# A change to a kernel

A Trainium2 kernel in raw Bass. Each change is traced through the code before it is run; then its result is given, and at the end why.

## The inputs

From the reference program:

~~~python
D_MODEL = 1024
BATCH = 1
SEQ = 512
DEPTH = 2
GRID_W = 64
CTX_LEN = 256
N_EVEN = (DEPTH + 1) // 2
N_ODD = DEPTH // 2
EPS = 1e-6
NA_HEADS = 8
NA_HEAD_DIM = 64
D_A = NA_HEADS * NA_HEAD_DIM
NA_WIN_H_MAX = 8
NA_WIN_W = 16
D_B = 512
CONV_WIDTH = 31
D_IN_AB = 3 * D_A + 2 * D_B
ML_HEADS = 8
ML_QK_DIM = 64
ML_V_DIM = 128
D_CQK = ML_HEADS * ML_QK_DIM
D_CV = ML_HEADS * ML_V_DIM
ML_SHORT_CONV = 5
ML_CHUNK = 128
D_IN_C = 2 * D_CQK + 2 * D_CV + 4 * ML_HEADS
ROPE_BASE = 10000.0
D_FF = ((math.ceil(8 * D_MODEL / 3) + 255) // 256) * 256
kernel_name = 'hybrid_na_conformer_mlstm_dit_block'
_drawn_inputs = setup_inputs
def setup_inputs(seed: int = 0) -> dict:
    key = jax.random.key(seed)
    ks = iter(jax.random.split(key, 40))
    nrm = lambda shape, s: jax.random.normal(next(ks), shape, jnp.float32) * s
    D = D_MODEL
    inp = {}
    inp['x'] = nrm((BATCH, SEQ, D), 1.0)
    inp['c'] = nrm((BATCH, D), 1.0)
    inp['ctx'] = nrm((BATCH, CTX_LEN, D), 1.0)
    inp['c_ctx'] = nrm((D,), 1.0)
    inp['ada_w'] = nrm((DEPTH, D, 6 * D), 0.5 * D ** -0.5)
    inp['ada_b'] = nrm((DEPTH, 6 * D), 0.02)
    inp['norm_mix_g'] = 1.0 + nrm((DEPTH, D), 0.02)
    inp['norm_ffn_g'] = 1.0 + nrm((DEPTH, D), 0.02)
    inp['ffn_w_gate'] = nrm((DEPTH, D, D_FF), D ** -0.5)
    inp['ffn_w_up'] = nrm((DEPTH, D, D_FF), D ** -0.5)
    inp['ffn_w_down'] = nrm((DEPTH, D_FF, D), D_FF ** -0.5)
    inp['ab_w_in'] = nrm((N_EVEN, D, D_IN_AB), D ** -0.5)
    inp['na_q_norm_g'] = 1.0 + nrm((N_EVEN, NA_HEAD_DIM), 0.02)
    inp['na_k_norm_g'] = 1.0 + nrm((N_EVEN, NA_HEAD_DIM), 0.02)
    inp['na_rpb'] = nrm((N_EVEN, NA_HEADS, 2 * NA_WIN_H_MAX - 1, 2 * NA_WIN_W - 1), 0.1)
    inp['conv_w'] = nrm((N_EVEN, CONV_WIDTH, D_B), CONV_WIDTH ** -0.5)
    inp['conv_b'] = nrm((N_EVEN, D_B), 0.02)
    inp['conv_ln_g'] = 1.0 + nrm((N_EVEN, D_B), 0.02)
    inp['conv_ln_b'] = nrm((N_EVEN, D_B), 0.02)
    inp['ab_w_out'] = nrm((N_EVEN, D_A + D_B, D), (D_A + D_B) ** -0.5)
    inp['ml_w_in'] = nrm((N_ODD, D, D_IN_C), D ** -0.5)
    inp['ml_conv_w'] = nrm((N_ODD, ML_SHORT_CONV, 2 * D_CQK), ML_SHORT_CONV ** -0.5)
    inp['ml_conv_b'] = nrm((N_ODD, 2 * D_CQK), 0.02)
    inp['ml_gate_b'] = jnp.concatenate([nrm((N_ODD, 2 * ML_HEADS), 0.1),
                                        3.0 + nrm((N_ODD, 2 * ML_HEADS), 0.5)], axis=-1)
    inp['ml_norm_g'] = 1.0 + nrm((N_ODD, D_CV), 0.02)
    inp['ml_w_out'] = nrm((N_ODD, D_CV, D), D_CV ** -0.5)
    return inp
def setup_inputs(seed=0):
    import zlib
    import numpy as np
    out = dict(_drawn_inputs(seed))
    spreads = {}
    factors = {'norm_mix_g': 8.0,
     'norm_ffn_g': 6.523,
     'na_q_norm_g': 8.0,
     'na_k_norm_g': 8.0,
     'na_rpb': 8.0,
     'conv_b': 8.0,
     'conv_ln_g': 24.254,
     'conv_ln_b': 25.829,
     'ml_conv_b': 64.0,
     'ml_norm_g': 64.0}
    for name, (base, spread) in spreads.items():
        noise = np.random.default_rng([zlib.crc32(name.encode()), seed]).standard_normal(out[name].shape)
        drawn = base * np.exp(spread * noise) if base else spread * noise
        out[name] = __import__('jax').numpy.asarray(drawn.astype(out[name].dtype))
    for name, factor in factors.items():
        out[name] = (out[name] * factor).astype(out[name].dtype)
    return out
~~~

## The kernel

This version passes the check below. Parts that the changes do not touch are left out, as marked.

~~~python
import concourse.bass as bass
from concourse import mybir
from contextlib import ExitStack
import numpy as np
D = 1024
KT = D // 128
LAT, CTX = 512, 256
T = LAT + CTX
F = 2816
FT = F // 128
GD_END = 24
GROUPS = ((0, 6), (6, 6), (12, 6), (18, 4))
PLAIN = 2
# ... lines 14 to 27 left out
R_F0 = R_O0 + 8
# ... lines 29 to 44 left out
for _name, _n in (("ident", 128), ("flip", 128), ("upto", 128), ("from", 128), ("pair", 128), ("ones", 128),
                  ("rot", 128), ("fold", 2), ("cos", LAT), ("sin", LAT)):
# ... lines 47 to 61 left out
AB_P = {x: p for p, x in enumerate(AB)}
AB_ROWS = tuple(R_V + hp if kind == "V" else R_AB + 4 * hp + "qkug".index(kind) for kind, hp in AB)
# ... lines 64 to 70 stand in the diff
def ended(s):
    return PRE + s // 3 if 0 <= s < 30 and s % 3 == 2 else None
# ... lines 73 to 92 left out
def program(nc, A, out):
# ... lines 94 to 96 left out
    with ctx:
        def sb(name, shape, dt=f32):
            return ctx.enter_context(nc.sbuf_tensor(name, shape, dt))
        def sem(name):
            return ctx.enter_context(nc.semaphore(name))
        X = sb("X", [128, KT, T])
        with nc.sbuf_tensor("h_early", [128, 2, KT * T], f32) as h_early:
            pass
        h_hi, h_lo = sb("h_hi", [128, KT, T], f32r), sb("h_lo", [128, KT, T], f32r)
        with nc.sbuf_tensor("c_early", [128, 2, KT * T], f32) as c_early:
            pass
        c_hi, c_lo = sb("c_hi", [128, KT, T], f32r), sb("c_lo", [128, KT, T], f32r)
        raw = sb("raw", [128, 2, 1024])
        with nc.sbuf_tensor("w_early", [128, 2, 2048], f32) as w_early:
            pass
        w_hi, w_lo = sb("w_hi", [128, 2, KT, 128], f32r), sb("w_lo", [128, 2, KT, 128], f32r)
        adaw = sb("adaw", [128, 2, 1024])
        small = sb("small", [128, NSM])
# ... lines 115 to 120 stand in the diff
        SUM_AT = 8 * HALF + 1408
        with nc.sbuf_tensor("scr", [128, NSCR], f32) as scr:
            pass
        sb("scr_low", [128, SUM_AT - 1408])
        slot4 = sb("slot4", [128, 2, 4, 128], f32r)
        sb("scr_mid", [128, 384])
        tw = sb("h_sums", [128, 2, 2, 4, HALF], f32r)
        sb("scr_top", [128, NSCR - SUM_AT - 16 * HALF])
        PS = ctx.enter_context(nc.psum_tensor("PS", [128, 8, 512], f32))
# ... lines 130 to 134 left out
        def cn(name):
            return const[:, CN[name][0]:CN[name][1]]
        def sm(name, i, n=1):
            return small[:, SM[name][0] + i:SM[name][0] + i + n]
        ident, flip, ones = cn("ident"), cn("flip"), cn("ones")
        Xf = X[:, :, :].rearrange("p k t -> p (k t)")
        def carve(base, at, *shape):
            n = int(np.prod(shape))
            v = base[:, at:at + n]
            if len(shape) == 2:
                v = v.rearrange("p (a b) -> p a b", a=shape[0])
            if len(shape) == 3:
                v = v.rearrange("p (a b c) -> p a b c", a=shape[0], b=shape[1])
            if len(shape) == 4:
                v = v.rearrange("p (a b c d) -> p a b c d", a=shape[0], b=shape[1], c=shape[2])
            return v, at + n
        ring, at = carve(scr, 0, 2, T)
        ring0 = adaw[:, :, :].rearrange("p a n -> p (a n)")[:, 0:2 * T].rearrange("p (a n) -> p a n", a=2)
        nacc, at = carve(scr, 9216, T)
        nrs, at = carve(scr, at, T)
        assert at <= NSCR
        sg, at = carve(scr, 0, T)
        ftmp, at = carve(scr, at, T)
        p1s, at = carve(scr, at, HALF)
        u2s, at = carve(scr, at, HALF)
        u3s, at = carve(scr, at, HALF)
        u4s, at = carve(scr, at, HALF)
        slot4_raw, at = carve(scr, at, 1024)
        adr_f, at = carve(scr, at, 384)
        assert at == SUM_AT
        tw_raw, at = carve(scr, at, 2, 2, 4 * HALF)
# ... lines 166 to 180 left out
        def chunk(q, c):
            return (raw, adaw)[q % 2][:, c]
# ... lines 183 to 192 left out
        SPAN = LAT + CTX + 30
        glu0, at = carve(Xf, 0, SPAN + 30)
# ... lines 195 to 201 stand in the diff
        c_up, c_dn = c_early[:, 0, 4 * T:8 * T], c_early[:, 1, 4 * T:8 * T]
        convy012, at = carve(c_dn, 0, 3, SPAN)
        dg, at = carve(c_dn, at, 2, 2, 128)
        assert at <= 4 * T
        bx1, at = carve(c_up, 0, 448 + 512 + 448)
        sgm, at = carve(c_up, at, T)
        convy3, _ = carve(c_up, 4 * T - SPAN, SPAN)
        assert at <= 4 * T - SPAN
        convy = [convy012[:, 0], convy012[:, 1], convy012[:, 2], convy3]
        Vt, at = carve(scr, 0, 7, 512)
        bx0, at = carve(scr, at, 448 + 512 + 448)
        bx = (bx0, bx1)
        qBs, at = carve(scr, at, 2, T)
        kBs, at = carve(scr, at, 2, T)
        Pb, at = carve(scr, at, 2, 2, 512)
        PTs, at = carve(scr, at, 2, 512)
        atmp, at = carve(scr, at, 16)
        assert at <= NSCR, at
        BX = (0, 448, 960)
# ... lines 221 to 226 stand in the diff
        m_up, m_dn = c_early[:, 0], c_early[:, 1]
        vaug_0, at = carve(m_up, 0, 2, NC, 129)
        Sst_0, at = carve(m_up, at, 2, 6, 129)
        kw, at = carve(m_up, at, 2, NC, 128)
        vt_0, at = carve(m_up, at, T)
        qs, at = carve(m_up, at, LAT)
        assert at <= KT * T
        qpad, at = carve(m_dn, 0, LAT + 4)
        kpad, at = carve(m_dn, at, LAT + CTX + 8)
        ks, at = carve(m_dn, at, LAT + 4 + CTX)
        vt_1, at = carve(m_dn, at, T)
        assert at <= KT * T
        og = m_dn.rearrange("p (k t) -> p k t", k=KT)[:, :, 0:LAT]
        vaug_1, at = carve(scr, 0, 2, NC, 129)
        Sst_1, at = carve(scr, at, 2, 6, 129)
        Eb, at = carve(scr, at, LAT)
        Pm, at = carve(scr, at, 2, LAT)
        qi, at = carve(scr, at, 2, LAT)
        kqm, at = carve(scr, at, LAT)
        ib, at = carve(scr, at, LAT)
        rsel, at = carve(scr, at, LAT)
        rs_r, ones_r = c_lo[0:112, 6:8, 512:768], c_hi[0:112, 7, 536:664]
        nsp, pickm = scr[0:112, 9824:10080], scr[0:112, 10080:10128]
        mt, at = carve(scr, at, LAT)
        otmp, at = carve(scr, at, 2, LAT)
        sqd = [m_dn[:, 768 * (4 + c // 2) + 512 + 128 * (c % 2):768 * (4 + c // 2) + 640 + 128 * (c % 2)] for c in range(CH)]
        nga, at = carve(scr, at, 96)
# ... lines 254 to 256 left out
        gT, at = carve(adf, 0, T)
        ab0, at = carve(adf, at, 2 * NC, 8)
        lf, at = carve(adf, at, 2 * NC, 8)
        bb, at = carve(adf, at, 2, 96)
        ga, at = carve(adf, at, 96)
        gm8, at = carve(adf, at, 130)
        be8, at = carve(adf, at, 130)
        m8, at = carve(adf, at, 132)
        mB, at = carve(adf, at, 96)
        rcol, at = carve(adf, at, 96)
        ge, _ = carve(scr, 10752, 3, 96)
        gx, _ = carve(scr, 11040, 96)
        dcomb, at = carve(adf, at, 2, 6)
        den, at = carve(adf, at, 2, CH)
        ssq, at = carve(adf, at, 2, CH)
# ... lines 272 to 275 left out
        eps, qg8 = sb("eps", [128, 1]), sb("qg8", [128, 1])
        wg_raw = scr[:, 6656:6912]
        wg_hi, wg_lo = (v[:, 6, 0:256].rearrange("p (k n) -> p k n", k=KT) for v in (c_hi, c_lo))
        s_raw = [sem("raw0_loaded"), sem("raw1_loaded")]
        s_hi, s_lo, s_gemm = sem("w_hi_ready"), sem("w_lo_ready"), sem("product_done")
        s_gf = [sem("psum0_free"), sem("psum1_free")]
        s_small, s_x, s_const = sem("small_loaded"), sem("x_loaded"), sem("const_loaded")
        s_trig = sem("trig_loaded")
# ... lines 284 to 289 stand in the diff
        s_sn, s_g0, s_u0, s_u1 = sem("partial_copied"), sem("gate0_summed"), sem("up0_summed"), sem("up1_summed")
        s_u2, s_u3, s_u4, s_g1s = sem("sum2_ready"), sem("sum3_ready"), sem("sum4_ready"), sem("gate1_summed")
# ... lines 292 to 295 left out
        s_sT, s_adm, s_mod, s_amod = sem("cond_ready"), sem("ada_product_done"), sem("mod_ready"), sem("amod_ready")
        s_sz, s_adr, s_ads = sem("cond_zeroed"), sem("ada_rows_copied"), sem("ada_sums_done")
# ... lines 298 to 311 left out
        s_lns, s_lnp, s_lna, s_lnd, s_cat = sem("ln_stat_done"), sem("ln_act"), sem("ln_rstd"), sem("ln_step"), sem("cat_ready")
# ... lines 313 to 332 left out
        def slot_free(engine, q, b):
# ... lines 334 to 338 left out
            elif b < 4:
                engine.wait_ge(s_gemm, R_F0 + 2 * PLAIN + 8 * g - (b < 2))
            else:
                engine.wait_ge(s_adm, 48 + 16 * g)
        @block.sync
        def _(sp):
            trig = CN["cos"][0]
            sp.dma_start(small[:], A["small"]).then_inc(s_small, 16)
            for i in range(4):
                sp.dma_start(X[:, 2 * i:2 * i + 2], A["xT"][:, 2 * i:2 * i + 2]).then_inc(s_xp[i], 16)
            sp.dma_start(const[:, 0:trig], A["const"][:, 0:trig]).then_inc(s_const, 16)
            for i in range(4):
                for c in range(2):
                    src = A["ada"][8 * c + 2 * i:8 * c + 2 * i + 2].rearrange("a p n -> p a n")
                    sp.dma_start(ada_w0[i][:, 2 * c:2 * c + 2], src).then_inc(s_ada0[i], 16)
                if i == 0:
                    for r in range(2):
                        sp.dma_start(raw[:, r], A["w"][AB_ROWS[r]]).then_inc(s_raw[r], 16)
            sp.dma_start(const[:, trig:NCN], A["const"][:, trig:NCN]).then_inc(s_trig, 16)
# ... lines 358 to 364 stand in the diff
                    sp.wait_ge(s_lo, r + (j - 1))
                    sp.dma_start(raw[:, j], src).then_inc(s_raw[j], 16)
            R = R_F0 + 2 * PLAIN
            for g in range(len(GROUPS)):
                for q in range(FIRST[g], PAIRS[g]):
                    for c in range(2):
                        if q == FIRST[g]:
                            sp.wait_ge(s_lo, R - 1 + c)
                        elif q == 1:
                            sp.wait_ge(s_adm, 48)
                        elif q == FIRST[g] + 1:
                            sp.wait_ge(s_adm, 48 + 16 * g)
                        else:
                            sp.wait_ge(s_bl, 7 * (q - 1))
                        sp.dma_start(chunk(q, c), A["w"][R + 2 * q + c]).then_inc(s_pw[q % 2][c], 16)
                for o in range(8):
                    if o < 2:
                        sp.wait_ge(s_bl, 7 * (PAIRS[g] - 1))
                    else:
                        sp.wait_ge(s_lo, R + o - 1)
                    sp.dma_start(raw[:, o % 2], A["w"][R + 2 * PAIRS[g] + o]).then_inc(s_raw[o % 2], 16)
                R += 8
            with sp.Fori(R_ML // 2, NP // 2) as i:
                r = sp.snap(2 * i)
                for j in range(2):
                    src = A["w"][bass.ds(sp.snap(r + (j + NR - NP)), 1)].rearrange("a p n -> p (a n)")
                    sp.wait_ge(s_lo, r + (j - 1))
                    sp.dma_start(raw[:, j], src).then_inc(s_raw[j], 16)
        @block.gpsimd
        def _(pool):
# ... lines 395 to 457 left out
        def split_hi(act, half, j, first=False):
            act.wait_ge(s_raw[j], 16 * half + 16)
            if not first:
                act.wait_ge(s_gemm, 2 * half + (j - 1))
            nc.scalar.activation(w_hi[:, j], raw[:, j].rearrange("p (k n) -> p k n", k=KT), ACT.Copy).then_inc(s_hi, 1)
        def split_lo(dve, half, j):
            dve.wait_ge(s_hi, 2 * half + (j + 1))
            nc.vector.tensor_tensor(w_lo[:, j], raw[:, j].rearrange("p (k n) -> p k n", k=KT),
                                    w_hi[:, j].bitcast(f32), ALU.subtract).then_inc(s_lo, 1)
        def block_hi(act, q, b):
# ... lines 468 to 472 left out
            nc.scalar.activation(SLOTS[BLOCK_SLOT[b]][0], block_raw(q, b), ACT.Copy).then_inc(s_bh, 1)
# ... lines 474 to 477 left out
        def product(pe, half, j, m_hi, m_lo, cols, k_tiles=KT, hidden=None, mark=None):
            pe.wait_ge(s_lo, 2 * half + (j + 1))
# ... lines 480 to 491 left out
            last.then_inc(s_gemm, 1)
# ... lines 493 to 501 left out
        def evicting(engine, p):
            engine.wait_ge(s_gemm, p + 1)
            if p >= 2:
# ... lines 505 to 511 stand in the diff
            engine.wait_ge(s_gf[i % 2], (R_ML + i) // 2 + 1)
# ... lines 513 to 537 left out
        def tmp(n, U, h=None):
# ... lines 539 to 549 left out
        def _(act):
            def ada_load(a):
                if a >= 18:
                    act.wait_ge(s_adm, a - 1)
                act.dma_start(adaw[:, a % 2], A["ada"][a]).then_inc(s_adl[a % 2], 16)
# ... lines 555 to 576 left out
            def ffn_first():
                R, half = R_F0, R_F0 // 2 + 1
                sums = [0]
                def sum_hi(i):
# ... lines 581 to 584 left out
                    nc.scalar.activation(SUMS[i][0], SUM_RAW[i], ACT.Copy).then_inc(s_th[i], 1)
                def gate_silu(half):
                    act.wait_ge(s_gemm, 2 * half + 1)
                    act.wait_ge(s_gf[1], half)
                    nc.scalar.activation(sg, G[0][:, 0:T], ACT.Silu).then_inc(s_gf[0], 1)
                def hidden_hi(f):
                    nc.scalar.activation(c_hi[:, f], ftmp, ACT.Copy).then_inc(s_hhi, 1)
# ... lines 592 to 600 left out
                def ada_next(r, i0=0, i1=4):
                    act.wait_ge(s_adm, 48 + 4 * r)
                    for i in range(i0, i1):
                        act.dma_start(adaf[i], A["ada"][48 + 4 * r + i]).then_inc(s_adf[i], 16)
                def ada_copy(r):
                    act.wait_ge(s_adm, 52 + 4 * r)
                    nc.scalar.activation(adr_f[:, 0:128], PS[:, 4, 0:128], ACT.Copy).then_inc(s_adr, 1)
# ... lines 608 to 620 left out
                for g, (f0, nf) in enumerate(GROUPS):
                    for q in range(FIRST[g], PAIRS[g]):
# ... lines 623 to 628 left out
                        nc.scalar.activation(p1s, partial(0), ACT.Copy).then_inc(s_sn, 1)
# ... lines 630 to 653 left out
                    if g == 3:
                        nc.scalar.preload_act_table_set(LOG_EXP)
                        act.dma_start(wg_raw, A["gate_w"]).then_inc(s_gw, 16)
                        act.dma_start(gb[0:32], A["gate_b"].rearrange("(n o) -> n o", o=1)).then_inc(s_gw, 16)
                    for o in range(8):
                        if g < 3 and o in (2, 4, 6):
                            ada_next(4 * g + o // 2)
                        if g == 3 and o == 4:
                            act.wait_ge(s_gw, 32)
                            nc.scalar.activation(wg_hi.rearrange("p k n -> p (k n)"), wg_raw, ACT.Copy).then_inc(s_wgh, 1)
# ... lines 664 to 675 left out
            def ffn():
                R = R_F1
                def hidden(half, i):
                    act.wait_ge(s_gemm, 2 * half + 1)
# ... lines 680 to 683 left out
                    nc.scalar.activation(c_hi[:, bass.ds(i, 1), 0:LAT].rearrange("p a n -> p (a n)"),
                                         ftmp[:, 0:LAT], ACT.Copy).then_inc(s_hhi, 1)
                for g, (f0, nf) in enumerate(GROUPS):
# ... lines 687 to 694 left out
                    with act.Fori(0, 4 - last) as i:
# ... lines 696 to 701 left out
            def out_proj(layer):
                R = R_O0 if layer == 0 else R_O1
                w = 1 + 2 * layer
                nc.scalar.preload_act_table_set(LOG_EXP)
                for o in range(8):
                    if o:
                        split_hi(act, (R + o + 1) // 2, (R + o + 1) % 2)
                    if o == 7:
# ... lines 710 to 716 stand in the diff
            act.wait_ge(s_small, 16)
            act.wait_ge(s_sz, 1)
            nc.scalar.activation(sT[:, :, 0:2], sm("c", 0, 16).rearrange("p (k s) -> p k s", s=2), ACT.Silu).then_inc(s_sT, 1)
# ... lines 720 to 725 left out
            for n in range(4):
                act.wait_ge(s_adm, 4 * n + 4)
                if n >= 2:
                    act.wait_ge(s_ads, n - 1)
                nc.scalar.activation(adr_0[:, n % 2], PS[:, 6 + n % 2, 0:128], ACT.Copy).then_inc(s_adr, 1)
# ... lines 731 to 733 left out
                act.wait_ge(s_mod, n + 1)
# ... lines 735 to 738 left out
            def v_out(i):
# ... lines 740 to 750 left out
                nc.scalar.activation(vT[:, LAT:T], g[:, LAT:T], ACT.Copy).then_inc(s_gf[p % 2], 1)
            def q_out(p, hp):
# ... lines 753 to 758 left out
                nc.scalar.activation(qB[:, LAT:T], g[:, LAT:T], ACT.Copy).then_inc(s_gf[p % 2], 1)
            def k_out(p, hp):
# ... lines 761 to 769 left out
                nc.scalar.activation(kB[:, LAT:T], g[:, LAT:T], ACT.Copy).then_inc(s_gf[p % 2], 1)
# ... lines 771 to 781 left out
            def g_out(p, hp):
# ... lines 783 to 785 left out
                nc.scalar.activation(sgm, ab_dst(p), ACT.Copy).then_inc(s_gf[p % 2], 1)
# ... lines 787 to 809 left out
            def probs_out(U):
# ... lines 811 to 814 left out
                nc.scalar.activation(PTs[:, :, 0:cols], PS[:, 6:8, 0:cols], ACT.Copy).then_inc(s_PT, 1)
            def attn_hi(U):
                act.wait_ge(s_O, U + 1)
                dst, src = attn_views(c_hi, U)
                nc.scalar.activation(dst, src, ACT.Copy).then_inc(s_ahi, 1)
# ... lines 820 to 822 left out
            def ada_rows_out(r):
# ... lines 824 to 830 stand in the diff
            split_next(3)
# ... lines 832 to 851 left out
            for U in range(NU):
# ... lines 853 to 856 left out
                if 1 <= U <= ADA_R:
# ... lines 858 to 860 left out
                if U + 1 < NU:
# ... lines 862 to 867 stand in the diff
                    if kind in ("q", "k"):
# ... lines 869 to 885 left out
                if U + 1 < ADA_R:
                    ada_round(U + 1)
                if U == 19:
# ... lines 889 to 892 left out
                    act.wait_ge(s_ads, 4 + ADA_R)
                    act.dma_start(X[:], A["xT"]).then_inc(s_x, 16)
                if U == 18:
                    act.wait_ge(s_lns, 2)
                    nc.scalar.activation(lnm, PSf[:, 0:T], ACT.Ln, scale=1.0 / 512, bias=eps[:]).then_inc(s_lna, 1)
                    act.wait_ge(s_lna, 1)
                    nc.scalar.activation(lnm, lnm, ACT.Exp, scale=-0.5).then_inc(s_lna, 1)
            nc.scalar.preload_act_table(ACT.Silu)
            for i in range(4):
# ... lines 902 to 904 left out
                nc.scalar.activation(lno[:, i % 2], lnt[:, i], ACT.Silu, scale=sm("ln_g", i), bias=sm("ln_b", i)).then_inc(s_lna, 1)
                act.wait_ge(s_lna, 2 * i + 3)
                nc.scalar.activation(c_hi[:, 4 + i], lno[:, i % 2], ACT.Copy).then_inc(s_lna, 1)
            out_proj(0)
# ... lines 909 to 915 stand in the diff
                split_hi(act, (R_ML + i) // 2, i % 2)
            def ml_out(i):
                act.wait_ge(s_gemm, R_ML + i + 1)
                src, hp, x = ml_psum(i), i // 4, i % 4
                if i >= 16:
                    nc.scalar.activation(og[:, i - 16], src, ACT.Copy).then_inc(s_gf[i % 2], 1)
                elif x == 0:
# ... lines 923 to 926 left out
                    nc.scalar.activation(qpad[:, 2:2 + LAT], src[:, 0:LAT], ACT.Copy).then_inc(s_gf[i % 2], 1)
                elif x == 1:
                    if hp:
                        act.wait_ge(s_mcv, 10 * hp)
                    nc.scalar.activation(kpad[:, 2:2 + LAT], src[:, 0:LAT], ACT.Copy)
                    nc.scalar.activation(kpad[:, LAT + 6:T + 6], src[:, LAT:T], ACT.Copy).then_inc(s_gf[i % 2], 1)
                else:
                    if hp:
                        act.wait_ge(s_vtp, 2 * hp + x - 3)
                    nc.scalar.activation(vt[x - 2], src, ACT.Copy).then_inc(s_gf[i % 2], 1)
# ... lines 937 to 983 left out
            def o_hi(o):
                act.wait_ge(s_otmp, o + 1)
                nc.scalar.activation(c_hi[:, o, 0:LAT], otmp[:, o % 2], ACT.Copy).then_inc(s_ohi, 1)
# ... lines 987 to 1071 left out
        def _(dve):
# ... lines 1073 to 1100 left out
            def mod_add(a, n, src):
                b = small[:, SM["ada_b"][0]:SM["ada_b"][1]]
                V.tensor_tensor(mod[:, a:a + n], src, b[:, a:a + n, None].to_broadcast([128, n, 2]), ALU.add)\
                    .then_inc(s_mod, 1)
# ... lines 1105 to 1108 left out
            def residual(half, j, o, gate, segs):
                dve.wait_ge(s_gemm, 2 * half + (j + 1))
# ... lines 1111 to 1116 left out
            def ffn_first():
# ... lines 1118 to 1126 left out
                def gated(half):
                    dve.wait_ge(s_gf[0], half + 1)
                    dve.wait_ge(s_gemm, 2 * half + 2)
# ... lines 1130 to 1152 left out
                def sums(q):
# ... lines 1154 to 1156 left out
                    if q in FIRST[1:]:
                        dve.wait_ge(s_adm, 48 + 16 * FIRST.index(q))
# ... lines 1159 to 1169 left out
                def up1(q):
# ... lines 1171 to 1174 left out
                    dve.wait_ge(s_hid, q + PLAIN)
# ... lines 1176 to 1188 left out
                def gated1(q):
                    dve.wait_ge(s_s1, q + 1)
                    dve.wait_ge(s_u1, q + 1)
# ... lines 1192 to 1198 stand in the diff
                dve.wait_ge(s_h, 16)
                whole(b12, h_hi[:, 0:4, HALF:T], h_lo[:, 0:4, HALF:T])
# ... lines 1201 to 1224 left out
                for g, (f0, nf) in enumerate(GROUPS):
# ... lines 1226 to 1263 left out
                    for o in range(8):
# ... lines 1265 to 1267 left out
                        if g < 3 and o == 6:
                            weight_sum(q + 1, 0)
                            block_lo(dve, q + 1, 0)
                            for i in (1, 2):
                                weight_sum(q + 1, i)
# ... lines 1273 to 1279 stand in the diff
                                V.tensor_tensor(wg_lo.rearrange("p k n -> p (k n)"), wg_raw,
                                                wg_hi.rearrange("p k n -> p (k n)").bitcast(f32), ALU.subtract).then_inc(s_wgl, 1)
# ... lines 1282 to 1288 left out
            def ffn():
                R = R_F1
                def hidden(half, i, n):
                    split_lo(dve, half + 1, 0)
                    dve.wait_ge(s_gf[0], half + 1)
                    dve.wait_ge(s_gemm, 2 * half + 2)
# ... lines 1295 to 1332 left out
            V.memset(sT[:], 0.0).then_inc(s_sz, 1)
# ... lines 1334 to 1340 left out
            for n in range(4):
                ks2 = slice(2 * n, 2 * n + 2)
                dve.wait_ge(s_ads, n + 1)
                V.tensor_tensor(pairs[:, :, ks2], ADP[n].rearrange("p (c k s) -> p c k s", c=2, k=2),
                                bias[:, :, ks2, None].to_broadcast([128, 2, 2, 2]), ALU.add).then_inc(s_mod, 1)
                dve.wait_ge(s_mod, n + 1)
# ... lines 1347 to 1420 left out
            def attn_lo(U):
                dve.wait_ge(s_ahi, U + 1)
                dst, src = attn_views(c_lo, U)
                hi, _ = attn_views(c_hi, U)
                V.tensor_tensor(dst, src, hi.bitcast(f32), ALU.subtract).then_inc(s_alo, 1)
            def ln_centre(i):
                for y, m in ((convy[i][:, 0:LAT], PSf[:, 0:LAT]), (convy[i][:, 542:798], PSf[:, LAT:T])):
                    V.scalar_tensor_tensor(out=y, in0=m, scalar=-1.0 / 512, in1=y, op0=ALU.mult, op1=ALU.add)\
# ... lines 1429 to 1434 stand in the diff
            conv_steps(4)
# ... lines 1436 to 1459 left out
            for U in range(NU):
# ... lines 1461 to 1487 left out
                    ln_centre(2 * U - 29)
# ... lines 1489 to 1494 stand in the diff
                    for i in range(2 * U - 38, 2 * U - 36):
                        for (a, b), y in (((0, LAT), convy[i][:, 0:LAT]), ((LAT, T), convy[i][:, 542:798])):
# ... lines 1497 to 1503 stand in the diff
            for i in range(4):
                dve.wait_ge(s_lna, 2 * i + 4)
# ... lines 1506 to 1508 left out
            norm(1)
# ... lines 1510 to 1516 stand in the diff
                g2[0] += 1
                i.then_inc(s_g2, 1)
                dve.wait_ge(s_g2, g2[0])
            cos, sin = cn("cos"), cn("sin")
# ... lines 1521 to 1742 left out
        def _(pe):
            MM = nc.tensor.matmul
            def norm_sum(w):
                pe.wait_ge(s_nacc, 6 * w + 6)
                for _, a, b in norm_cols(w):
                    MM(SSN[w][:, a:b], ones, nacc[:, a:b], start=True, stop=False)
                pe.wait_ge(s_nsq, 8 * w + 8)
                for _, a, b in norm_cols(w):
                    last = MM(SSN[w][:, a:b], ones, norm_ring(w)[:, 1, a:b], start=False, stop=True)
                last.then_inc(s_nss, 1)
            def first_pair(w, half, cols, k0=0, k1=KT):
                if k0 == 0:
                    pe.wait_ge(s_lo, 2 * half + 2)
# ... lines 1756 to 1761 left out
                for k, j in steps:
                    pe.wait_ge(s_h, 8 * w + k + 1)
                    for n, (x, m) in enumerate(((w_hi, h_hi), (w_hi, h_lo), (w_lo, h_hi))):
                        for a, b in cols[j]:
                            last = MM(G[j][:, a:b], x[:, j, k], m[:, k, a:b],
# ... lines 1767 to 1786 stand in the diff
                pick = ident.rearrange("p (g r) -> p g r", g=4)[:, :, 0:2]
                MM(dst.rearrange("p (g s) -> p g s", g=4), adr, pick, start=True, stop=True).then_inc(s_ads, 1)
            def block(q, b):
                g = FIRST.index(q) if q in FIRST else None
                pe.wait_ge(s_bl, 7 * q + b + 1)
                if q:
                    pe.wait_ge((s_sn, s_u3, s_u2, s_g0, s_u1, s_u0, s_g1s)[b], q)
# ... lines 1794 to 1800 stand in the diff
                for k in range(4):
                    for n, (x, m) in enumerate(((w_h, m_h), (w_h, m_l), (w_l, m_h))):
                        last = MM(partial(b), x[:, k], m[:, k], start=(k == 0 and n == 0), stop=(k == 3 and n == 2))
                last.then_inc(s_bp, 1)
            def ffn_first():
                R = R_F0
# ... lines 1807 to 1809 left out
                R += 2 * PLAIN
                for g, (f0, nf) in enumerate(GROUPS):
# ... lines 1812 to 1815 left out
                    for o in range(8):
                        product(pe, (R + o) // 2, o % 2, c_hi, c_lo, BOTH, nf, f0 + nf)
                        r = 4 * g + o // 2
# ... lines 1819 to 1831 stand in the diff
                R = R_F1
                first_pair(3, R // 2, (ONLY, ONLY))
                for g, (f0, nf) in enumerate(GROUPS):
                    with pe.Fori(1 if g == 0 else 0, nf) as i:
# ... lines 1836 to 1841 left out
                    with pe.Fori(0, 4) as i:
# ... lines 1843 to 1846 left out
            def cat_pair():
# ... lines 1848 to 1854 stand in the diff
                    if k < 4:
# ... lines 1856 to 1858 left out
                    for n, (x, m) in enumerate(((w_hi, c_hi), (w_hi, c_lo), (w_lo, c_hi))):
                        for a, b in BOTH:
                            last = MM(G[j][:, a:b], x[:, j, k], m[:, k, a:b],
                                      start=(k == 0 and n == 0), stop=(k == KT - 1 and n == 2))
                    if k == KT - 1:
                        last.then_inc(s_gemm, 1)
            def gate_pair():
                steps = [(k, 0) for k in range(6)] + [(k, 1) for k in range(3)] + [(6, 0), (7, 0)] + [(k, 1) for k in range(3, 8)]
                for k, j in steps:
                    if k == 0:
                        pe.wait_ge(s_lo, R_O1 + j + 1)
                        pe.wait_ge(s_gf[j], R_O1 // 2)
                    pe.wait_ge(s_ocat, k + 1)
                    for n, (x, m) in enumerate(((w_hi, c_hi), (w_hi, c_lo), (w_lo, c_hi))):
                        last = MM(G[j][:, 0:LAT], x[:, j, k], m[:, k, 0:LAT], start=(k == 0 and n == 0),
                                  stop=(k == KT - 1 and n == 2))
                    if k == KT - 1:
                        last.then_inc(s_gemm, 1)
# ... lines 1877 to 1887 left out
            pe.wait_ge(s_const, 16)
            norm_sum(0)
            for n in range(4):
                pe.wait_ge(s_ada0[n], 32)
                if n >= 2:
                    pe.wait_ge(s_adr, n - 1)
# ... lines 1894 to 1896 left out
                if n >= 2:
                    pe.wait_ge(s_mod, n - 1)
                pe.wait_ge(s_adr, n + 1)
# ... lines 1900 to 1903 left out
            def ab_product(p, k0=0, k1=KT):
                dst = ab_dst(p)
                if k0 == 0:
                    pe.wait_ge(s_lo, p + 1)
# ... lines 1908 to 1914 left out
                if k1 == KT:
                    last.then_inc(s_gemm, 1)
# ... lines 1917 to 1940 left out
            def transpose_probs(U):
                for h in (1, 0):
                    if U and h:
                        pe.wait_ge(s_PT, U)
                        pe.wait_ge(s_mod, 3 + min(U, ADA_R + 1))
# ... lines 1946 to 1981 left out
            for U in range(NU):
# ... lines 1983 to 1987 left out
                for p in (a1, b2, AB_P["V", 1] if U == 1 else None):
                    kind, hp = kind_of(p)
                    if kind in ("q", "k"):
                        m = 2 * hp + (kind == "k")
                        pe.wait_ge(s_adr, 4 + min(U, ADA_R))
                        qk_sum(m)
                    if kind == "V":
                        vi = hp
                        pe.wait_ge(s_adr, 4 + min(U, ADA_R))
                        transpose_v(pe, vi)
                if U == 15:
                    pe.wait_ge(s_conv, 4 * TAPS)
                    evicted(pe, 19)
                    for i in range(4):
                        MM(PSf[:, 0:LAT], ones, convy[i][:, 0:LAT], start=(i == 0), stop=(i == 3))
                        last = MM(PSf[:, LAT:T], ones, convy[i][:, 542:798], start=(i == 0), stop=(i == 3))
                    last.then_inc(s_lns, 1)
                if U == 18:
                    pe.wait_ge(s_lnd, 8)
                    for i in range(4):
                        pe.wait_ge(s_lnp, 2 * i + 2)
                        for a, b in BOTH:
                            last = MM(PSf[:, a:b], ones, lnt[:, i, a:b], start=(i == 0), stop=(i == 3))
                    last.then_inc(s_lns, 1)
# ... lines 2012 to 2029 stand in the diff
            out_proj(0)
# ... lines 2031 to 2033 left out
            def gate_logits(k):
                for n, (x, m) in enumerate(((wg_hi, h_hi), (wg_hi, h_lo), (wg_lo, h_hi))):
                    for a, b in BOTH:
                        last = MM(PSf[0:32, 2048 + a:2048 + b], x[:, k], m[:, k, a:b],
# ... lines 2038 to 2040 left out
            def first_ml(j, k):
                for n, (x, m) in enumerate(((w_hi, h_hi), (w_hi, h_lo), (w_lo, h_hi))):
                    for a, b in (ONLY, BOTH)[j]:
                        last = MM(G[j][:, a:b], x[:, j, k], m[:, k, a:b],
                                  start=(k == 0 and n == 0), stop=(k == KT - 1 and n == 2))
                if k == KT - 1:
                    last.then_inc(s_gemm, 1)
            def gates_spread():
                pe.wait_ge(s_g3, 1)
                for c in range(NC):
                    for d in range(2):
                        at = 96 * d + 16 * gate_at(d, c)
                        pick = ident[0:32, 0:32].rearrange("p (a d h) -> p d a h", a=2, d=2)[:, d]
                        last = MM(PS[:, 6, at:at + 16].rearrange("p (a h) -> p a h", a=2), gT[0:32, 128 * c:128 * c + 128],
                                  pick, start=True, stop=True)
                last.then_inc(s_g1, 1)
            pe.wait_ge(s_wgl, 1)
# ... lines 2058 to 2064 stand in the diff
                first_ml(0, k)
                first_ml(1, k)
# ... lines 2067 to 2075 left out
            def ml_product(i, k0=0, k1=KT):
                dst = ml_psum(i)
                if k0 == 0:
                    pe.wait_ge(s_lo, R_ML + i + 1)
# ... lines 2080 to 2085 left out
                if k1 == KT:
                    last.then_inc(s_gemm, 1)
            def rotate(hp):
# ... lines 2089 to 2093 left out
                for x, y in enumerate((qs, ks)):
                    MM(PS[:, 2 + x], cn("rot"), y[:, 0:LAT], start=True, stop=True).then_inc(s_rot, 1)
# ... lines 2096 to 2139 left out
            def maxima(n):
# ... lines 2141 to 2143 left out
                MM(PS[:, 5].rearrange("p (a i) -> p a i", a=2), ones_r, rs_r, start=True, stop=True).then_inc(s_R, 1)
# ... lines 2145 to 2285 left out
def _constants():
# ... lines 2287 to 2298 left out
    fold = np.stack([p % 32 == 0, p % 32 == 1], 1)
# ... lines 2300 to 2302 left out
def kernel(**inputs):
# ... lines 2304 to 2306 left out
    arrays, A = {}, {}
    for name, v in _layout(inputs).items():
        a = np.ascontiguousarray(v)
        arrays[f"in_{name}"] = a
        A[name] = nc.dram_tensor(f"in_{name}", a.shape, mybir.dt.from_np(a.dtype), kind="ExternalInput").ap()
# ... lines 2312 to 2316 left out
~~~

## The check

Each version is built for the chip and then run in the instruction-level simulator with its race detector on. The run must end, and the outputs must be finite and agree with the reference within bounds. A version can fail by a data race, a semaphore race, a deadlock, NaN or inf, wrong values, a read of memory that it has not written, or a refusal by the build. The simulator fills memory that was never written with NaN and refuses most reads of bytes that still belong to an earlier tile. The race detector takes semaphore waits and drains, with what follows from them, as order. Queue order serves between TensorE's matmuls and transposes, except in the row-tile case below; on another engine it does not order a compute instruction's write after an earlier compute instruction's read, whatever the distance. It also counts as data races, when nothing orders them, two engines on one PSUM bank and 32-partition quadrant, reads included; two matmuls from different row tiles of one tiling mode into one bank and quadrant; and two Pool instructions in which different Q7 cores both read or both write the same 16 partitions, the cores being counted from each operand's start partition. A wait on an engine's compute instruction covers its earlier compute instructions. Most reads of SBUF or PSUM bytes last written under another tensor's name are refused, padding included.

## Change 1, to the kernel above

~~~diff
--- before.py
+++ after.py
@@ -64,7 +64,8 @@
 PRE = 10
 NU = 24
 SLOT_K = ((0, 3), (3, 6), (6, 8))
-ADA_R = 16
+ADA_R = 8
+LATE, LATE_TURN = {17: 0, 19: 1, 20: 2, 21: 3}, {18: 0, 20: 1, 21: 2, 22: 3}
 TAIL = 17
 def slot_part(s):
     return (PRE + s // 3, *SLOT_K[s % 3]) if s < 30 else None
@@ -115,6 +116,7 @@
         const = sb("const", [128, NCN])
         mod = sb("mod", [128, 96, 2])
         amod = sb("amod", [128, 4, KT, 2])
+        fold2 = sb("fold2", [128, 4])
         sT = sb("sT", [128, KT, 32])
         NSCR = 11200
         HALF = T // 2
@@ -195,7 +197,7 @@
         glu1, at = carve(Xf, at, SPAN + 30)
         braw, at = carve(Xf, at, ROWS, 8, 32)
         vT, at = carve(Xf, at, T)
-        adr_m, at = carve(Xf, at, 256)
+        adr_m, at = carve(Xf, at, 128)
         sq, at = carve(Xf, at, T)
         assert at <= KT * T
         glus = (glu0, glu1)
@@ -221,6 +223,10 @@
         lnt, at = carve(h_early[:, 0], 0, 4, T)
         lnm, at = carve(h_early[:, 0], at, T)
         lno, _ = carve(h_early[:, 1], 0, 2, T)
+        late, at = carve(h_early[:, 1], 2 * T, 4, 1024)
+        adr_l, at = carve(h_early[:, 1], at, 128)
+        late2, _ = carve(h_early[:, 0], 5 * T, 2, 1024)
+        LATE_W = ([late[:, i] for i in range(4)], [adaw[:, 0], adaw[:, 1], late2[:, 0], late2[:, 1]])
         hsum, at = carve(Xf, 0, CH, 8, 128)
         qkr, at = carve(Xf, at, 2, 2, LAT)
         assert at <= KT * T
@@ -284,6 +290,7 @@
         s_xp = [sem(f"x_part{i}_loaded") for i in range(4)]
         s_ada0 = [sem(f"ada_first{i}_loaded") for i in range(4)]
         s_adl = [sem("ada0_loaded"), sem("ada1_loaded")]
+        s_adL, s_f2 = [sem("ada_late0_loaded"), sem("ada_late1_loaded")], sem("fold_ready")
         s_adf = [sem(f"ada_ffn{i}_loaded") for i in range(4)]
         s_pw = [[sem(f"pair{e}_{c}_loaded") for c in "gu"] for e in range(2)]
         s_bh, s_bl, s_bp, s_sb = sem("block_hi_ready"), sem("block_lo_ready"), sem("block_done"), sem("weight_sum_ready")
@@ -358,7 +365,23 @@
             for p in range(2, 20):
                 sp.wait_ge(s_lo, p - 1)
                 sp.dma_start(raw[:, p % 2], A["w"][AB_ROWS[p]]).then_inc(s_raw[p % 2], 16)
-            with sp.Fori(10, R_F0 // 2 + PLAIN) as i:
+            def ada_late(r):
+                for i in range(4):
+                    sp.dma_start(LATE_W[r % 2][i], A["ada"][32 + 4 * r + i]).then_inc(s_adL[r % 2], 16)
+            for r in (20, 21):
+                sp.wait_ge(s_lo, r - 1)
+                sp.dma_start(raw[:, r % 2], A["w"][r]).then_inc(s_raw[r % 2], 16)
+            sp.wait_ge(s_gemm, 20)
+            ada_late(0)
+            sp.wait_ge(s_adm, 16 + 2 * ADA_R)
+            ada_late(1)
+            for r in (22, 23):
+                sp.wait_ge(s_lo, r - 1)
+                sp.dma_start(raw[:, r % 2], A["w"][r]).then_inc(s_raw[r % 2], 16)
+            for r in (2, 3):
+                sp.wait_ge(s_adm, 28 + 4 * r)
+                ada_late(r)
+            with sp.Fori(12, R_F0 // 2 + PLAIN) as i:
                 r = sp.snap(2 * i)
                 for j in range(2):
                     src = A["w"][bass.ds(sp.snap(r + j), 1)].rearrange("a p n -> p (a n)")
@@ -505,7 +528,7 @@
                 engine.wait_ge(s_gf[p % 2], p // 2)
         OT = [PS[:, 6 if U < TAIL or U == NU - 1 else 2 + U % 2, 0:128] for U in range(NU)]
         ADP = [PSf[:, (4 + n % 2) * 512 + 8 * n:(4 + n % 2) * 512 + 8 * n + 8] for n in range(4)]
-        ADM = PS[:, 7, 0:4]
+        ADM, ADL = PS[:, 7, 0:4], PS[:, 1, 384:392]
         ADQ = PSf[:, 5 * 512:5 * 512 + 8]
         LAY_COLS = (BOTH, ONLY)
         def ml_evicted(engine, i):
@@ -710,7 +733,7 @@
                         split_hi(act, (R + 9) // 2, 1)
                     x_updated(w, o)
                 norm_rstd(w)
-                act.wait_ge(s_mod, (20, 32)[layer])
+                act.wait_ge(s_mod, (16, 28)[layer])
                 for k in range(KT):
                     norm_hi(w, k)
                 nc.scalar.preload_act_table(ACT.Silu)
@@ -824,7 +847,7 @@
                 act.wait_ge(s_adm, 16 + 2 * r + 2)
                 if r:
                     act.wait_ge(s_ads, 4 + r)
-                nc.scalar.activation(adr_m, PS[:, 3, 256:512], ACT.Copy).then_inc(s_adr, 1)
+                nc.scalar.activation(adr_m, PS[:, 3, 256:384], ACT.Copy).then_inc(s_adr, 1)
             split_next(2)
             ab_out(0)
             g_sigmoid(0)
@@ -862,6 +885,11 @@
                     exponentials(U + 1)
                 if U > 15:
                     probs_out(U)
+                if U in LATE:
+                    r = LATE[U]
+                    act.wait_ge(s_adm, 36 + 4 * r)
+                    act.wait_ge(s_ads, 12 + r)
+                    nc.scalar.activation(adr_l, PS[:, 1, 256:384], ACT.Copy).then_inc(s_adr, 1)
                 ab_square(b)
                 for p in (a1, b2):
                     kind, hp = kind_of(p)
@@ -909,7 +937,7 @@
             ffn_first()
             act.dma_start(x_spill, X[:, :, 0:LAT]).then_inc(s_spill, 16)
             norm_rstd(2)
-            act.wait_ge(s_mod, 22)
+            act.wait_ge(s_mod, 18)
             for k in range(KT):
                 norm_hi(2, k)
             def ml_split(i):
@@ -1192,7 +1220,7 @@
                     V.tensor_tensor(ftmp[:, HALF:T], ftmp[:, HALF:T], sg[:, HALF:T], ALU.mult).then_inc(s_f, 1)
                 def ada_mods(r):
                     a = 48 + 4 * r
-                    dve.wait_ge(s_ads, 21 + r)
+                    dve.wait_ge(s_ads, 17 + r)
                     b = small[:, SM["ada_b"][0]:SM["ada_b"][1]]
                     V.tensor_tensor(mod[:, a:a + 4], ADQ.rearrange("p (a s) -> p a s", s=2),
                                     b[:, a:a + 4, None].to_broadcast([128, 4, 2]), ALU.add).then_inc(s_mod, 1)
@@ -1273,7 +1301,7 @@
                             block_lo(dve, q + 1, 1)
                         if g == 3:
                             if o == 0:
-                                dve.wait_ge(s_mod, 24)
+                                dve.wait_ge(s_mod, 20)
                                 gain(2, sm("mix_g", 8, 8))
                             if o == 4:
                                 dve.wait_ge(s_wgh, 1)
@@ -1429,6 +1457,11 @@
                         .then_inc(s_lnd, 1)
             split_rest(2)
             dve.wait_ge(s_q8, 1)
+            V.memset(fold2[:], 0.0).then_inc(s_f2, 1)
+            dve.wait_ge(s_f2, 1)
+            dve.wait_ge(s_const, 16)
+            for a in range(2):
+                V.tensor_copy(fold2[64 * a:64 * a + 64, 2 * a:2 * a + 2], cn("fold")[64 * a:64 * a + 64]).then_inc(s_f2, 1)
             dve.wait_ge(s_zero, 4)
             glu_out(1, 0)
             split_rest(3)
@@ -1489,6 +1522,10 @@
                 if 1 <= U <= ADA_R:
                     dve.wait_ge(s_ads, 4 + U)
                     mod_add(14 + 2 * U, 2, ADM.rearrange("p (a s) -> p a s", s=2))
+                if U in LATE_TURN:
+                    r = LATE_TURN[U]
+                    dve.wait_ge(s_ads, 13 + r)
+                    mod_add(32 + 4 * r, 4, ADL.rearrange("p (a s) -> p a s", s=2))
                 if U in (19, 20):
                     dve.wait_ge(s_lna, 2)
                     dve.wait_ge(s_lnp, 8)
@@ -1497,7 +1534,7 @@
                             V.tensor_tensor(lnt[:, i, a:b], y, lnm[:, a:b], ALU.mult).then_inc(s_lnd, 1)
                 attn_lo(U)
             assert cs[0] == 4 * TAPS, cs[0]
-            dve.wait_ge(s_mod, 20)
+            dve.wait_ge(s_mod, 16)
             gain(1, sm("ffn_g", 0, 8))
             dve.wait_ge(s_amod, 5)
             dve.wait_ge(s_lnd, 16)
@@ -1510,7 +1547,7 @@
             ffn_first()
             dve.wait_ge(s_amod, 6)
             norm(2)
-            dve.wait_ge(s_mod, 32)
+            dve.wait_ge(s_mod, 28)
             gain(3, sm("ffn_g", 8, 8))
             g2 = [0]
             def step(i):
@@ -1767,20 +1804,19 @@
                                       start=(k == 0 and n == 0), stop=(k == KT - 1 and n == 2))
                     if k == KT - 1:
                         last.then_inc(s_gemm, 1)
-            def ada_row(w, bank, q):
-                for k in range(KT):
-                    g = 32 * (k % 4)
-                    last = MM(PS[g:g + 32, bank, 128 * q:128 * q + 128], sT[:, k], w[:, 128 * k:128 * k + 128],
-                              start=(k < 4), stop=(k >= 4))
-                last.then_inc(s_adm, 1)
-            def ada_sums(adr, dst):
-                for q in range(2):
-                    last = MM(dst[:, 2 * q:2 * q + 2], adr[:, 128 * q:128 * q + 128], cn("fold"), start=True, stop=True)
-                last.then_inc(s_ads, 1)
-            def ada_four(ws, bank):
+            def ada_two(ws):
+                for k in range(4):
+                    for g in range(4):
+                        kk = k + 4 * (g % 2)
+                        last = MM(PS[32 * g:32 * g + 32, 3, 256:384], sT[:, kk], ws[g // 2][:, 128 * kk:128 * kk + 128],
+                                  start=(k == 0), stop=(k == 3))
+                last.then_inc(s_adm, 2)
+            def ada_two_turned():
+                MM(ADM, adr_m, fold2[:], start=True, stop=True).then_inc(s_ads, 1)
+            def ada_four(ws, bank, at=0):
                 for k in range(KT):
                     for q, w in enumerate(ws):
-                        last = MM(PS[32 * q:32 * q + 32, bank, 0:128], sT[:, k], w[:, 128 * k:128 * k + 128],
+                        last = MM(PS[32 * q:32 * q + 32, bank, at:at + 128], sT[:, k], w[:, 128 * k:128 * k + 128],
                                   start=(k == 0), stop=(k == KT - 1))
                 last.then_inc(s_adm, 4)
             def ada_turned(adr, dst):
@@ -1794,7 +1830,7 @@
                 if g is not None and b in (0, 2):
                     pe.wait_ge(s_gf[b // 2], R_F0 // 2 + PLAIN + 4 * g)
                 if g and b == 4:
-                    pe.wait_ge(s_mod, 20 + 4 * g)
+                    pe.wait_ge(s_mod, 16 + 4 * g)
                 if q == 0 and b in (1, 2, 4, 5):
                     pe.wait_ge(s_tl[{1: 2, 2: 1, 4: 0, 5: 3}[b]], 1)
                 (w_h, w_l), (m_h, m_l) = SLOTS[BLOCK_SLOT[b]], MOVING[b]
@@ -1819,13 +1855,13 @@
                         if g == 3:
                             continue
                         if o % 2 == 0:
-                            pe.wait_ge(s_adr, 20 + r)
+                            pe.wait_ge(s_adr, 16 + r)
                             for i in range(4):
                                 pe.wait_ge(s_adf[i], 16 * r + 16)
                             ada_four(adaf, 4)
                         else:
-                            pe.wait_ge(s_adr, 21 + r)
-                            pe.wait_ge(s_mod, 20 + r)
+                            pe.wait_ge(s_adr, 17 + r)
+                            pe.wait_ge(s_mod, 16 + r)
                             ada_turned(adr_f[:, 0:128], ADQ)
                     R += 8
             def ffn():
@@ -1848,7 +1884,7 @@
                 pe.wait_ge(s_lo, R_O0 + 2)
                 pe.wait_ge(s_lnd, 8)
                 pe.wait_ge(s_lna, 1)
-                pe.wait_ge(s_mod, 20)
+                pe.wait_ge(s_mod, 16)
                 pe.wait_ge(s_alo, NU - 1)
                 steps = [(k, j) for k in range(6) for j in range(2)] + [(k, j) for j in range(2) for k in (6, 7)]
                 for k, j in steps:
@@ -2012,18 +2048,32 @@
                 part = slot_part(2 * U)
                 if part:
                     ab_product(*part)
+                if U in LATE_TURN:
+                    r = LATE_TURN[U]
+                    pe.wait_ge(s_adr, 13 + r)
+                    if r:
+                        pe.wait_ge(s_mod, 12 + r)
+                    ada_turned(adr_l, ADL)
+                if U in LATE:
+                    r = LATE[U]
+                    pe.wait_ge(s_adL[r % 2], 64 * (r // 2) + 64)
+                    if r == 1:
+                        pe.wait_ge(s_lna, 1)
+                    ada_four(LATE_W[r % 2], 1, 256)
                 attend(U)
                 if 1 <= U <= ADA_R:
                     pe.wait_ge(s_adr, 4 + U)
-                    ada_sums(adr_m, ADM)
+                    if U == 1:
+                        pe.wait_ge(s_f2, 3)
+                    ada_two_turned()
                 if U < ADA_R:
                     if m is not None:
                         pe.wait_ge(s_ln, m + 1)
                     if vi is not None:
                         pe.wait_ge(s_v, 2 * vi + 2)
-                    for a in (16 + 2 * U, 17 + 2 * U):
-                        pe.wait_ge(s_adl[a % 2], 16 * ((a - 16) // 2) + 16)
-                        ada_row(adaw[:, a % 2], 3, 2 + a % 2)
+                    for j in range(2):
+                        pe.wait_ge(s_adl[j], 16 * U + 16)
+                    ada_two((adaw[:, 0], adaw[:, 1]))
                 part = slot_part(2 * U + 1)
                 if part:
                     ab_product(*part)
@@ -2058,7 +2108,7 @@
             pe.wait_ge(s_lo, R_ML + 2)
             pe.wait_ge(s_gf[0], R_ML // 2)
             pe.wait_ge(s_gf[1], R_ML // 2)
-            pe.wait_ge(s_mod, 32)
+            pe.wait_ge(s_mod, 28)
             for k in range(KT - 2):
                 pe.wait_ge(s_h, 16 + k + 1)
                 gate_logits(k)
~~~

### Trace

1. Hunks in order.
   - `ADA_R` 16 to 8; new `LATE`, `LATE_TURN` tables.
   - New SBUF `fold2` [128,4]; `adr_m` 128 wide.
   - New carves `late`, `adr_l`, `late2` in `h_early`; `LATE_W`.
   - New semaphores `s_adL`, `s_f2`.
   - SP: `ada_late`, weight rows 20 to 23 unrolled, `Fori` from 12.
   - `ADL = PS[:, 1, 384:392]`.
   - ACT: `s_mod` constants, narrower `adr_m` copy, late copy from `PS[:, 1, 256:384]`.
   - DVE: `s_ads`/`s_mod` constants, `fold2` fill, late `mod_add` of 4.
   - PE: `ada_two`, `ada_two_turned`, `ada_four(at)`, constants, late matmuls and turns at U = 17 to 22.

2. Do the counts of `s_adm` agree? The start gives 16. Eight rounds of `then_inc(s_adm, 2)` give 32. Four late rounds of 4 give 36, 40, 44, 48. ACT waits for `36 + 4 * r`: 36 first, 48 last. The FFN's 48 base holds. SP waits 32 before reusing `adaw`, then for r=2 waits 36 (round 0 finished with `late`), and for r=3 waits 40. These fit.

3. The other counters: `s_ads` and `s_adr` are 4 + 8 = 12, then 16. The late turn waits `s_adr` 13+r, the DVE waits `s_ads` 13+r. `s_mod` reaches 12 after round 8 and 16 after the late ones; 12 FFN rounds make 28. `16 + 4 * g`, 18 and 20 follow. `transpose_probs` waits at most 3 + 9 = 12, which is reached at U=8. No deadlock shows here.

4. Are all ada rows covered? Rounds use 16 to 31, late uses 32 to 47, FFN starts at 48. Modulations: U=1 writes 16,17; U=8 writes 30,31; late r=0 writes 32 to 35, r=3 writes 44 to 47. Complete.

5. Is `ada_two` arithmetic right? Group g=0 sums w0 over kk 0 to 3, g=1 sums w0 over 4 to 7, g=2 and 3 do w1. `fold2` columns 0:2 hold the fold on partitions 0:64 and columns 2:4 on 64:128, so each turned pair sums both halves. Each group starts its own quadrant; the Trainium skill, on PSUM, states that `first_mm` clears one bank by the quadrants written, so the four interleaved groups do not disturb each other.

6. Who writes `fold2` before its first read? Memset gives 1, two copies give 3, and PE waits `s_f2` 3 at U=1. The copies wait for the memset and `s_const`. That closes.

7. Do late carves fit? `h_early[:,1]`: 1536 + 4096 + 128 = 5760, within 6144. `late2`: 3840 + 2048 = 5888. `lnt`, `lnm` end at 3840; `lno` ends at 1536. No overlap. SP waits `s_gemm` 20 before loading over `h`, when all 20 products have read it. The views `late` and `adr_l` share the name `h_early`, written under it by the DMA and ACT. Rows 20 to 23 on `raw` keep the same sequence and wait `s_lo` r-1 as the loop did.

8. Could late matmuls clear an open accumulation in bank 1? `slot_part` runs for s < 30, so the last part is at U=14. LN sums at U=15 and U=18 each close within their block. PE order keeps the late groups outside them. No bits are lost.

9. Which other engines use bank 1 then? `PSf[:, 0:T]` with T=768 covers bank 0 and columns 0:256 of bank 1. Its readers are `ln_centre` on DVE and, at the end of ACT's turn 18, `nc.scalar.activation(lnm, PSf[:, 0:T], ACT.Ln, ...)`. The new late region is columns 256:392 of the same bank, all partitions. The Trainium skill on PSUM states that two engines in one bank and quadrant collide even at disjoint columns, reads against reads included. So each pair needs a semaphore.

10. Turn 17 to 18. ACT's turn 17 waits `s_adm` 36 and copies `PS[:, 1, 256:384]`. PE at U=18 writes the second LN sums into bank 1 after `s_lnd` 8 and `s_lnp` 2 to 8. Its `pe.wait_ge(s_adr, 13 + r)` comes only below those sums. Is the copy finished first? The printed `s_PT` waits reach 18, and `probs_out(17)` precedes the copy in ACT's turn, so they do not cover it. The top of PE's turn (1983 to 1987) is left out; this stays open on that line, though nothing printed orders it.

11. Turn 18, PE against the Ln. `ada_turned(adr_l, ADL)` writes bank 1 after the LN sums with waits `s_adr` 13 only. `attn_hi(18)` waits `s_O` 19, which comes after that turn; if ACT calls it before Ln in turn 18 (lines 869 to 885 left out), the write is ordered before the Ln. Possibly closed.

12. Turn 18, DVE against the Ln. DVE waits `s_ads` 13, then `mod_add(32, 4, ADL...)` reads bank 1. ACT waits `s_lns` 2 and reads `PSf[:, 0:T]`, bank 1 included.
    - Is Ln before the read? `s_ads` 13 comes from PE's turn 18, and that turn waits for `s_adr` 13 from ACT's turn 17, not for Ln.
    - Is the read before Ln? Its increment is `s_mod` 13; the Ln's printed waits are `s_lns` only. After `mod_add` in turn 18, DVE has only `attn_lo(18)`, whose `s_alo` comes after `s_ahi` 19.
    
    The first PE wait for this `s_mod` is 12 + 1 at U=19, later than the `s_lns` that frees the Ln. So neither order follows: two readers of bank 1, same quadrants, unordered.

13. The author's added guard `if r == 1: pe.wait_ge(s_lna, 1)` holds back the U=19 matmuls behind the Ln, but it does not touch the U=18 turn or its DVE read. For U=17, whether `ln_centre` at U=16 is ordered before `ada_four` hangs on left-out waits; the printed line waits only for `s_adL[0]`.

14. Weighing. Counts, values, space and first writes close. The fault that stands out is the bank 1 pair of step 12, DVE's `ADL` read against ACT's Ln, which the detector should report by missing order whatever the timing; step 10 adds a likely second. The forecast is a data race through a PSUM bank conflict.

Verdict before the run: it fails with a data race (chance of passing: 13 in 100).

### Result

The version failed with a data race.

~~~text
PsumBankConflict: PSUM bank conflict (core 0): PE WRITE(PS) and the earlier Activation READ(PS) both use PSUM bank 1, partitions 0-31, and nothing orders them: the earlier instruction is Activation instruction #243 and engine PE is only synchronized with Activation instructions through #242.
Prior Instruction I-1090 : ACT Activation wait:S[ada_sums_done]>=12 out=[dt.float32@h_early_set+11776:[[12288, 128], [1, 128]]] in=[dt.float32@PS_set+768:[[4096, 128], [1, 128]], 0, 1, 0] func=ActivationFunctionType.Copy  update:S[ada_rows_copied]++1
Current Instruction I-8548 :  PE Matmult out=[dt.float32@PS_set+512:[[4096, 128], [1, 256]]] in=[dt.float32@h_early_set+512:[[12288, 128], [1, 256]], dt.float32@const_set+640:[[1922, 128], [1, 128]]] start_tensor_calc=True stop_tensor_calc=False tile_size=(128, 128) tile_position=(0, 0) 
~~~

## Trying a fix

Step 10: Activation #243, reading `PS_set+768`, is turn 17's late copy; PE's turn-18 sum at `PS_set+512` needs `s_adr` 13 first. Same slip: step 12's Ln needs `s_mod` 13; turns 20 and 21 need `s_mod` 14 and 15 between DVE's `ADL` read and `ada_four`.

~~~diff
--- before.py
+++ after.py
@@ -922,4 +922,5 @@
                     act.dma_start(X[:], A["xT"]).then_inc(s_x, 16)
                 if U == 18:
+                    act.wait_ge(s_mod, 13)
                     act.wait_ge(s_lns, 2)
                     nc.scalar.activation(lnm, PSf[:, 0:T], ACT.Ln, scale=1.0 / 512, bias=eps[:]).then_inc(s_lna, 1)
@@ -2040,4 +2041,5 @@
                     last.then_inc(s_lns, 1)
                 if U == 18:
+                    pe.wait_ge(s_adr, 13)
                     pe.wait_ge(s_lnd, 8)
                     for i in range(4):
@@ -2060,4 +2062,6 @@
                     if r == 1:
                         pe.wait_ge(s_lna, 1)
+                    if r > 1:
+                        pe.wait_ge(s_mod, 12 + r)
                     ada_four(LATE_W[r % 2], 1, 256)
                 attend(U)
~~~

The copy's `s_adr` 13 now precedes the sums. `s_mod` 13 puts PE's `ADL` write and DVE's read before the Ln, and `s_lna` 1 carries that to turn 19. Counts 14 and 15 hold back the next `ada_four`, and through `s_adm` the next copy. The risk is a deadlock, if left-out DVE lines ahead of `mod_add` need PE's `attend` of that turn; likely they do not, since those turns have no projection work left. Chance of passing: 80 in 100.

The patched version passed the check.

The run confirms that the three hunks pass together; none was tested alone, and the patched version was not run on a chip. The patch cures the fault: turn 18's sums, the Ln and the `ada_four` of turns 20 and 21 each gain a wait for the access they must not meet. It gives up those overlaps in bank 1 and no part of the change. The forecast that no deadlock was likely guessed at left-out DVE lines; the pass shows that none occurs, but does not show those lines.

## Why change 1 failed

Before the change, the printed users of bank 1 in turn 18 were the second sums, ordered after `ln_centre` by `s_lnd` 8, and the Ln, ordered after them by `s_lns` 2. The late columns added other users, and turn 18's sums got no wait above them for turn 17's late copy. The Trainium skill on PSUM says that accesses of two engines that overlap in time in one bank and quadrant raise `PSUM_COLLISION`, at disjoint columns too, and that a colliding read mostly gets wrong data. A chip would be harmed whenever the copy and the sums overlap; how often they would was not measured.

The trace in hindsight. The outcome was right, but the closing steps led with another pair. Step 10 found the reported one and left it open on the top of the PE turn; the message settles that nothing there helps. Step 14 made it "a likely second" behind "the bank 1 pair of step 12".

Step 12's pair was not run alone. In the failing code it looks unordered, subject to left-out lines, and the patched version orders it through `s_mod` 13. One detail of step 12 is false: in the failing code the first PE wait for `s_mod` 13 is at U=20, since `LATE_TURN[20]` is 1, not at U=19. That is still later than the `s_lns` that frees the Ln, so its conclusion stands.

Step 11's doubt goes with the same wait, because PE's `ADL` write comes before DVE's read. Step 13's `ln_centre` doubt is settled: the patched version keeps that `ada_four` at U=17 and passes. The trace did not look at turns 20 and 21, where `ada_four` follows `ada_turned` on PE while DVE may still be reading `ADL`; no run reported that pair.

To carry over. When spare columns of a PSUM bank are given to new work, list every other engine's access to the same 32-partition quadrants of that bank. For each pair find an order through waits, direct or by way of other engines, whose last wait stands above the later access. A wait later in the same turn does not cover matmuls issued before it.
